# A change to a kernel

A Trainium2 kernel in raw Bass. Each change is traced through the code before it is run; then its result is given, and at the end why.

## The inputs

From the reference program:

~~~python
D_MODEL = 1024
BATCH = 1
SEQ = 256
DEPTH = 2
CONV_WIDTH = D_MODEL // 2
CONV_HEADS = 8
CONV_K = 3
POOL_WIDTH = D_MODEL // 2
POOL_WINDOWS = (2, 4, 8, 16)
POOL_GROUPS = len(POOL_WINDOWS)
POOL_GROUP_DIM = POOL_WIDTH // POOL_GROUPS
MIX_WIDTH = CONV_WIDTH + POOL_WIDTH
IN_COLS = 4 * CONV_WIDTH + 2 * POOL_WIDTH
NORM_EPS = 1e-6
N_MIXERS = 4
HEAD_DIM = 64
Q_BLOCK = 128
D_FF = 2816
EPS = 1e-6
NEG = -1e30
FORCE = 1e9
NSA_HQ = 16
NSA_HKV = 4
CMP_BLOCK = 32
CMP_STRIDE = 16
CMP_HIDDEN = 256
SEL_BLOCK = 64
SEL_TOPK = 16
NSA_WINDOW = 512
NSA_IN = NSA_HQ * HEAD_DIM + 6 * NSA_HKV * HEAD_DIM + 3 * NSA_HQ
DIFF_H = 8
DIFF_IN = 3 * DIFF_H * 2 * HEAD_DIM
GDN_H = 8
GDN_DK = 128
GDN_DV = 128
GDN_CONV = 4
GDN_CHUNK = 64
GDN_QKV = GDN_H * (2 * GDN_DK + GDN_DV)
GDN_IN = GDN_QKV + 2 * GDN_H + GDN_H * GDN_DV
SWA_HQ = 16
SWA_HKV = 4
SWA_WINDOW = 128
SWA_IN = (SWA_HQ + 2 * SWA_HKV) * HEAD_DIM
f32 = jnp.float32
_drawn_inputs = setup_inputs
def setup_inputs(seed=0):
    out = dict(first_inputs(seed))
    for name, value in second_inputs(seed + 1).items():
        if name != "x":
            out[name + "_2"] = value
    return out
def setup_inputs(seed=0):
    import zlib
    import numpy as np
    out = dict(_drawn_inputs(seed))
    spreads = {}
    factors = {'g_post': 2.785,
     'ffn1_norm_2': 5.364,
     'mix_norm_2': 3.338,
     'ffn2_norm_2': 6.351,
     'nsa_q_norm_2': 8.0,
     'nsa_k_norm_2': 8.0,
     'nsa_cmp_pos_2': 8.0,
     'diff_q_norm_2': 5.885,
     'diff_k_norm_2': 7.162,
     'diff_subln_2': 7.621}
    for name, (base, spread) in spreads.items():
        noise = np.random.default_rng([zlib.crc32(name.encode()), seed]).standard_normal(out[name].shape)
        drawn = base * np.exp(spread * noise) if base else spread * noise
        out[name] = __import__('jax').numpy.asarray(drawn.astype(out[name].dtype))
    for name, factor in factors.items():
        out[name] = (out[name] * factor).astype(out[name].dtype)
    return out
~~~

## The kernel

This version passes the check below. Parts that the changes do not touch are left out, as marked.

~~~python
import math
from contextlib import ExitStack
import concourse.bass as bass
from concourse import mybir
from concourse.alu_op_type import AluOpType as ALU
F32 = mybir.dt.float32
F32R = mybir.dt.float32r
I32 = mybir.dt.int32
ACT = mybir.ActivationFunctionType
AX = mybir.AxisListType
P = 128
T = 256
TT = T // P
D = 1024
KD = D // P
# ... lines 16 to 20 left out
DFF = 2816
NPAIR = DFF // 256
DH = 64
HQ = 16
HKV = 4
G = HQ // HKV
CMP_HIDDEN = 256
CMP_TILES = 32 * DH // P
NCMP = T // 16 - 1
# ... lines 30 to 33 left out
RAW = 3
SPL = 3
LEAD = SPL - 1
CH = 2048
CC = 256
A_GPRE, A_GPOST, A_F1, A_MIX, A_F2, A_POOL, A_CONV, A_N = 0, 16, 32, 48, 64, 80, 88, 112
B_BADA, B_POS, B_NQ, B_NK, B_DQ, B_DK, B_SUB, B_N = 0, 48, 80, 81, 84, 85, 86, 87
IN1_ORDER = [8, 9, 0, 1, 4, 5, 10, 11, 6, 7, 2, 3]
DIFF_ORDER = [0, 4, 1, 5, 8, 2, 6, 9, 3, 7, 10, 11]
NHP = DIFF_H // 2
SEED = 0x5F3759DF - 0x400000 - 2 ** 31
# ... lines 45 to 51 stand in the diff
NSA_ORDER = [6, 8, 0, 10, 7, 1, 9, 4, 2, 5, 3]
N_NSA_SQ = 1 + HKV
ENTRY_FFN = {0: 0, 1: 2, 2: 3, 3: 5}
ENTRY_NSA, ENTRY_DIFF = 1, 4
# ... lines 56 to 59 left out
        self.sem, self.n, self.it, self.per = sem, 0, None, 0
# ... lines 61 to 65 left out
        return n if self.it is None else n + self.it * self.per
def stream_items():
    def pair(f):
        return [("pair", f, half) for half in range(2)]
# ... lines 70 to 86 stand in the diff
        if n in GATE_CHUNKS:
            items.append(side.pop(0))
    items += [("w", "out1", 1, c) for c in OUT1_ORDER]
    def ffn(q):
        got = []
        for j in range(NPAIR):
            got += [("w", "fin", q, j, 0), ("w", "fin", q, j, 1)]
            if j:
                got.append(("w", "fout", q, j - 1))
        return got + [("w", "fout", q, NPAIR - 1)]
    items += ffn(0)
    items += [("w", "nsa", c) for c in NSA_ORDER[:10]]
    items += [("w", "cmp", 0, half) for half in range(2)]
    items += [("w", "nsa", NSA_ORDER[10])]
    items += [("w", "cmp", 1, half) for half in range(2)]
    items += [("w", "nsao", c) for c in range(4)]
    items += ffn(1) + ffn(2)
    items += [("w", "diff", c) for c in DIFF_ORDER]
    items += [("w", "diffo", c) for c in range(4)]
    items += ffn(3)
    return items
def two_blocks_kernel(nc, a, out):
    ctx = ExitStack()
    with ctx:
        def sb(name, shape, dt=F32):
            return ctx.enter_context(nc.sbuf_tensor(name, shape, dt))
        def sem(name):
            return ctx.enter_context(nc.semaphore(name))
        x = sb("x", [P, TT, D])
        xn = sb("xn", [P, TT, D])
        proj = sb("proj", [P, 2 * 3072])
        pf = proj[:, :].rearrange("p (k t) -> p k t", t=T)
        raw = sb("raw", [P, RAW, CH])
        whi = sb("whi", [P, SPL, CH], F32R)
        wlo = sb("wlo", [P, SPL, CH], F32R)
        hT = sb("hT", [P, 2, KD, T], F32R)
        hT_hi, hT_lo = hT[:, 0], hT[:, 1]
        sT_hi = sb("sT_hi", [P, KD, T], F32R)
        sT_lo = sb("sT_lo", [P, KD, T], F32R)
# ... lines 126 to 129 left out
        dist = sb("dist", [P, T])
        dist_c = sb("dist_c", [P, TT, NCMP])
        ident = sb("ident", [P, P])
        ones = sb("ones", [P, P])
        colA = sb("colA", [P, A_N])
        colB = sb("colB", [P, B_N])
# ... lines 136 to 140 left out
        cact = sb("cact", [P, KD])
        mod = sb("mod", [P, 24])
        gain1 = sb("gain1", [P, 2, KD])
        shift1 = sb("shift1", [P, 2, KD])
        gate_col = sb("gate_col", [P, KD])
# ... lines 146 to 156 left out
        region = sb("region", [P, 7 * 1024])
        acc_ada = region[:, 0:3072]
        diag = xn[:, 0, :]
        rowsA = region[:, 5120:5120 + P]
# ... lines 161 to 167 stand in the diff
        p0 = proj[:, 16 * T:20 * T].rearrange("p (t n) -> p t n", t=TT)
        z1 = region[:, 6144:7168].rearrange("p (g t) -> p g t", t=T)
        win0 = bias[:, 8:12, :]
        win1 = bias[:, 12:14, :].rearrange("p h n -> p (h n)").rearrange("p (g t) -> p g t", t=P)
        v1 = scratch[:, 0:1024].rearrange("p (g t) -> p g t", t=T)
        silu_a = region[:, 4096:5120].rearrange("p (b n) -> p b n", b=2)
        sact = region[:, 5120:5632]
        h1 = region[:, 5120:7168].rearrange("p (k t) -> p k t", t=T)
        rdiag = xn[:, 0, 0:T]
        rsB = xn[:, 1, 0:T]
        qT = region[:, 0:2048].rearrange("p (h t) -> p h t", t=T)
        kT = region[:, 2048:4096].rearrange("p (h t) -> p h t", t=T)
        sc = region[:, 4096:7168].rearrange("p (b n) -> p b n", b=3)
        pT = scratch.rearrange("p (b n) -> p b n", b=2)
        dsq = pT[:, :, 512:1024]
        cmpR = xn[:, 0, 512:992].rearrange("p (m n) -> p m n", m=CMP_TILES)
# ... lines 184 to 196 left out
        sel = dist[0:HKV * NCMP, 0:240].rearrange("p (f m) -> p f m", f=2)
        vmask = sb("vmask", [8 * NCMP, 8])
        gates = sb("gates", [P, TT, NGATE])
        gatesT = region[0:NGATE, 6144:6144 + T]
# ... lines 201 to 203 left out
        rowsC = cmp_small[0:KD, 0:P]
        otmp = region[:, 6144:6656]
        wtmp = proj[:, wt0:wt0 + 512]
        whi_f, hT_hi_f, sT_hi_f, cmp_hi_f = (v.bitcast(F32) for v in (whi[:, :, :], hT_hi, sT_hi[:, :, :], cmp_hi))
        acc = ctx.enter_context(nc.psum_tensor("acc", [P, 8, 512], F32))
        raw_landed = [sem(f"raw_landed{i}") for i in range(RAW)]
        params_landed = sem("params_landed")
# ... lines 211 to 213 left out
        consts_ready = sem("consts_ready")
# ... lines 215 to 217 left out
        raw_done = sem("raw_done")
# ... lines 219 to 243 left out
        win_ready = sem("win_ready")
        early_landed = sem("early_landed")
        early_ps = sem("early_ps")
        early_cols = sem("early_cols")
# ... lines 248 to 254 stand in the diff
        rows_done = sem("rows_done")
        u_ps = sem("u_ps")
        u_ready = sem("u_ready")
        z_ready = sem("z_ready")
# ... lines 259 to 318 left out
        items = stream_items()
# ... lines 320 to 328 left out
        def source(item):
            if item[0] == "pair":
                f, half = item[1:]
# ... lines 332 to 376 left out
        def gain_at(e):
            return (A_F1, A_MIX, A_F2, A_F1 + KD, A_MIX + KD, A_F2 + KD)[e]
# ... lines 379 to 384 left out
        def transfers(r):
            return 2 if items[r][0] == "pair" else 1
        def landed_value(r, it=0):
            return it * (16 * 6 // RAW) + sum(transfers(q) for q in range(r % RAW, r + 1, RAW)) * 16
        block = ctx.enter_context(nc.Block())
        @block.sync
        def _(sp):
            def load(r):
                if r >= RAW:
                    sp.wait_ge(raw_done, r - RAW + 1)
                src = source(items[r])
                if items[r][0] == "pair":
                    for s in range(2):
                        sp.dma_start(raw_view(r % RAW, src)[:, :, s, :], src[:, :, s, :]).then_inc(raw_landed[r % RAW], 16)
                    return
                sp.dma_start(raw_view(r % RAW, src), src).then_inc(raw_landed[r % RAW], 16)
            def ffn_loads(q, r0):
# ... lines 402 to 405 left out
                with sp.Fori(0, 4) as it:
                    for c in range(6):
                        r, j = r0 + 5 + c, 2 + c // 3
                        sp.wait_ge(raw_done, it * 6 + (r - RAW + 1))
                        if c % 3 < 2:
                            src = w_in_v[:, :, bass.ds(it * (2 * CC) + ((c % 3) * DFF + j * CC), CC)]
                            dst = raw_view(r % RAW, w_in_v[:, :, 0:CC])
                        else:
                            src = w_out_v[:, bass.ds(it * 2 + (j - 1), 1)].rearrange("p c k n -> p (c k) n")
                            dst = raw_view(r % RAW, w_out_v[:, 0])
                        sp.dma_start(dst, src).then_inc(raw_landed[r % RAW], 16)
# ... lines 417 to 419 left out
            while r < len(items):
                if items[r][1] == "fin":
                    ffn_loads(items[r][2], r)
# ... lines 423 to 433 left out
        def _(pool):
            steps = Tally(pool_step)
            def step(ins):
                pool.wait_ge(pool_step, steps.add(ins))
            step(nc.gpsimd.memset(power[:, :], -0.5))
            step(nc.gpsimd.memset(ident[:, :], 0.0))
            step(nc.gpsimd.affine_select(out=ident[:, :], in_=ident[:, :], compare_op=ALU.not_equal, fill=1.0,
                                         base=0, pattern=[[-1, P]], channel_multiplier=1))
# ... lines 442 to 468 stand in the diff
                nc.gpsimd.tensor_tensor(rs[:, at:at + 1], ms[:, at:at + 1], power[:, 0:1], ALU.pow).then_inc(rs_ready, 1)
            def inverse_halves(n, at):
                pool.wait_ge(ss_ready, n + 1)
# ... lines 472 to 477 left out
            def inverse_x(e):
                for tt in range(TT):
# ... lines 480 to 482 left out
                    step(nc.gpsimd.tensor_tensor(rsx[:, tt:tt + 1], mean, power[:, 0:1], ALU.pow))
                    step(nc.gpsimd.tensor_scalar(rsx[:, 2 + tt:3 + tt], rsx[:, tt:tt + 1], 0.5, None, ALU.mult))
                    if e not in (ENTRY_NSA, ENTRY_DIFF):
# ... lines 486 to 495 stand in the diff
                    step(nc.gpsimd.memset(m, 1.0 / w))
                    step(nc.gpsimd.affine_select(out=m, in_=m, compare_op=ALU.is_ge, fill=0.0, base=0,
                                                 pattern=[[1, T]], channel_multiplier=-1))
                    step(nc.gpsimd.affine_select(out=m, in_=m, compare_op=ALU.is_ge, fill=0.0, base=w - 1,
                                                 pattern=[[-1, T]], channel_multiplier=1))
                    step(nc.gpsimd.tensor_tensor(win1[:, g, :], m[:, 0:P], ident[:, :], ALU.subtract))
            def count_windows():
                pool.wait_ge(colsd_ready, 1)
                for g in range(4):
                    m = win0[:, g, :]
                    step(nc.gpsimd.tensor_tensor(m[:, 0:16], m[:, 0:16], count_fix[:, g, :], ALU.mult))
# ... lines 507 to 512 stand in the diff
            pool.dma_start(w2[:, :, :, :], a["nsa_cmp_w2_2"][0].rearrange("v (k p) d -> p v k d", p=P))\
               .then_inc(wsmall_landed, 16)
            pool.dma_start(lam[:, :, :], a["diff_lambda_2"][0].partition_broadcast(P)).then_inc(wsmall_landed, 16)
            count_windows()
            for n, at in enumerate((2, 0, 3, 1)):
# ... lines 518 to 522 left out
            for h in range(HQ):
                slope = 2.0 ** (-0.5 * (h + 1))
                step(nc.gpsimd.tensor_scalar(bias[:, h, :], dist[:, :], -slope, None, ALU.mult))
                step(nc.gpsimd.affine_select(out=bias[:, h, :], in_=bias[:, h, :], compare_op=ALU.is_ge,
                                             fill=NEG, base=P, pattern=[[-1, T]], channel_multiplier=1))
                step(nc.gpsimd.tensor_scalar(bias_c[:, :, h, :], dist_c[:, :, :], -slope, None, ALU.mult))
                step(nc.gpsimd.affine_select(out=bias_c[:, :, h, :], in_=bias_c[:, :, h, :], compare_op=ALU.is_ge,
                                             fill=NEG, base=-31, pattern=[[P, TT], [-16, NCMP]],
                                             channel_multiplier=1))
            step(nc.gpsimd.memset(kblk[:, :, :], 0.0))
            step(nc.gpsimd.memset(sel[:, :, :], 0.0))
            for f in range(2):
                v = sel[:, f, :].rearrange("p (j g n) -> p j g n", j=2, g=G)
                step(nc.gpsimd.affine_select(out=v, in_=v, compare_op=ALU.not_equal, fill=1.0, base=-2 * NCMP * f,
                                             pattern=[[-NCMP, 2], [0, G], [-1, NCMP]], channel_multiplier=1))
            step(nc.gpsimd.memset(vmask[:, :], 1.0))
            step(nc.gpsimd.affine_select(out=vmask[:, :], in_=vmask[:, :], compare_op=ALU.is_ge, fill=0.0, base=0,
                                         pattern=[[-NCMP, 8]], channel_multiplier=1))
            step(nc.gpsimd.affine_select(out=vmask[:, :], in_=vmask[:, :], compare_op=ALU.is_ge, fill=0.0,
                                         base=NCMP - 1, pattern=[[NCMP, 8]], channel_multiplier=-1))
            step(nc.gpsimd.memset(dist_c[:, :, :], 1.0))
            nc.gpsimd.affine_select(out=dist_c[:, :, :], in_=dist_c[:, :, :], compare_op=ALU.is_ge, fill=0.0,
                                    base=-31, pattern=[[P, TT], [-16, NCMP]],
                                    channel_multiplier=1).then_inc(bias_ready, 1)
# ... lines 547 to 625 left out
        def _(act):
            steps = Tally(act_step)
            def step(ins):
                act.wait_ge(act_step, steps.value(steps.add(ins)))
# ... lines 630 to 635 left out
            def split_hi(w, it=0, n=CH):
                r = w_raw[w]
                act.wait_ge(raw_landed[r % RAW], landed_value(r, it))
                if w >= SPL:
                    act.wait_ge(chunk_used, it * 6 + (w - SPL + 1))
                nc.scalar.activation(whi[:, w % SPL, 0:n], raw[:, r % RAW, 0:n], ACT.Copy).then_inc(hi_ready, 1)
            def split_to(w):
                while split_at[0] <= min(w, NW - 1):
                    split_hi(split_at[0], n=size(items[w_raw[split_at[0]]]))
                    split_at[0] += 1
            def sumsq_block(tt):
# ... lines 647 to 649 left out
                act.sem_inc(ss_ready, 1)
            def sumsq_tile(e, tt):
# ... lines 652 to 654 left out
                act.sem_inc(ss_ready, 1)
# ... lines 656 to 666 left out
            def to_features(l, tt=None, hf=None):
                b = turn_base(l, 1)
                for kt in range(KD) if hf is None else range(4 * hf, 4 * hf + 4):
# ... lines 670 to 672 left out
                    if tt is None:
                        src = acc[:, kt // 4:kt // 4 + b + 1:b, ks]
                        dst = h1[:, kt, :].rearrange("p (t n) -> p t n", t=TT)
                    else:
                        src, dst = acc[:, b * tt + kt // 4, ks], h1[:, kt, tt * P:(tt + 1) * P]
                    nc.scalar.activation(dst, src, ACT.Identity, bias=shift1[:, l, kt:kt + 1],
                                         scale=gain1[:, l, kt:kt + 1]).then_inc(feat_hi, 1)
            def ffn(q):
# ... lines 681 to 694 left out
                def silu_tokens():
# ... lines 696 to 702 left out
                    act.sem_inc(scaled, 1)
                    act.sem_inc(silu_ready, 1)
# ... lines 705 to 752 left out
            nc.scalar.activation(cact[:, :], acc[:, 7, 0:KD], ACT.Silu).then_inc(cact_ready, 1)
            nc.scalar.activation(lam_s[:, 7:8], acc[:, 7, 0:1], ACT.Copy).then_inc(silu_ready, 1)
            def square_x(tt):
                step(nc.scalar.activation(scratch[:, tt * D:(tt + 1) * D], x[:, tt, :], ACT.Square,
                                          scale=D ** -0.5, accum_out=stat[:, tt:tt + 1]))
                act.sem_inc(ss_ready, 1)
# ... lines 759 to 773 left out
            def evict_cols(n, bank):
                c = COLS1[n][0]
# ... lines 776 to 783 left out
            def taps(l):
                act.wait_ge(z_ready, l + 1)
                tap = A_CONV + 12 * l + 8
# ... lines 787 to 789 left out
            def gate_diag(l):
                act.wait_ge(gate_col_ready, l + 1)
                for kt in range(KD):
# ... lines 793 to 801 left out
            square_x(1)
            act.wait_ge(rs_ready, 1)
            nc.scalar.activation(xn[:, 0, :], x[:, 0, :], ACT.Copy, scale=rs[:, 0:1]).then_inc(xn0_ready, 1)
            for hf in range(2):
# ... lines 806 to 813 stand in the diff
            split_to(3)
            features(2)
            split_to(4)
# ... lines 817 to 825 stand in the diff
            evict_cols(0, 7)
            pool_rows(0)
            split_to(b0 + 3)
            evict_cols(1, 6)
            split_to(b0 + 4)
            evict_cols(2, 0)
            split_to(b0 + 5)
            evict_cols(3, 1)
            gate_diag(0)
            split_to(b0 + 6)
# ... lines 836 to 839 left out
            split_to(b0 + 7)
            gate_row_out(0)
            evict_cols(5, 3)
            for l in range(2):
# ... lines 844 to 850 left out
                for n, c in enumerate(IN1_ORDER):
# ... lines 852 to 873 left out
                for c in OUT1_ORDER[:3 if l else 2]:
                    split_to(w_at[("out1", l, c)] + LEAD)
                for tt in range(TT):
# ... lines 877 to 882 left out
                    act.sem_inc(ss_ready, 1)
# ... lines 884 to 890 left out
            def square_y(tt, nh):
# ... lines 892 to 896 left out
                act.sem_inc(ss_ready if nh else y_squared, 1)
# ... lines 898 to 923 left out
            def square_k():
                act.wait_ge(proj_ready, 24 + 2)
                src = pj[:, :, 1536:2560].rearrange("p t (b n) -> p t b n", b=2)[:, :, :, 0:256]
                nc.scalar.activation(xn[:, :, 512:1024].rearrange("p t (b n) -> p t b n", b=2), src, ACT.Square)\
                  .then_inc(qsq_ready, 1)
            def square_q(h):
                act.wait_ge(proj_ready, 24 + NSA_ORDER.index(h) + 1)
# ... lines 931 to 980 left out
            def cmpk_square():
# ... lines 982 to 984 left out
                act.sem_inc(cmpk_sq, 1)
            def copy_kblk():
                act.wait_ge(kcn_ps, 1)
                act.wait_ge(bias_ready, 1)
                for e in range(2):
                    half = slice(e * DH, (e + 1) * DH)
                    nc.scalar.activation(kblk[half, :, e * NCMP:(e + 1) * NCMP],
                                         acc[half, 4, 384:384 + HKV * NCMP].rearrange("p (h n) -> p h n", h=HKV),
                                         ACT.Copy, scale=colB[half, B_NK:B_NK + 1]).then_inc(cmp_sb, 1)
# ... lines 994 to 1207 left out
        def _(dve):
            steps = Tally(dve_step)
            def step(ins):
                dve.wait_ge(dve_step, steps.value(steps.add(ins)))
            raw_at = [0]
            def split_lo(r, n, w, it=0):
                dve.wait_ge(hi_ready, it * 6 + (w + 1))
                nc.vector.tensor_tensor(wlo[:, w % SPL, 0:n], raw[:, r % RAW, 0:n], whi_f[:, w % SPL, 0:n],
                                        ALU.subtract).then_inc(raw_done, 1)
# ... lines 1217 to 1221 left out
            def accumulate_ada(r, kind, l, c):
                dve.wait_ge(raw_landed[r % RAW], landed_value(r))
                if kind == "ada":
                    add_row(acc_ada[:, 0:2 * D], raw[:, r % RAW, :], c).then_inc(raw_done, 1)
                else:
# ... lines 1227 to 1230 left out
                    add_row(dst, raw[:, r % RAW, D:2 * D], 2 * c + 1).then_inc(raw_done, 1)
                dve.wait_ge(raw_done, r + 1)
                if (kind, c) == ("gate", 3) or (kind, l, c) == ("ada", 1, KD - 1):
                    dve.sem_inc(ada_ready, 1)
# ... lines 1235 to 1285 left out
            def ffn(q):
# ... lines 1287 to 1338 left out
                raw_at[0] = r0 + 29 + LEAD
# ... lines 1340 to 1344 left out
            def ada_chunks(n):
                for _ in range(n):
                    accumulate_ada(raw_at[0], *items[raw_at[0]])
                    raw_at[0] += 1
            def row_lo(n):
                for _ in range(n):
# ... lines 1351 to 1363 stand in the diff
                    r = raw_at[0]
                    dve.wait_ge(raw_landed[r % RAW], landed_value(r))
                    for k in range(4):
                        ins = add_row(dst, raw[:, r % RAW, k * 512:(k + 1) * 512].rearrange("p (s n) -> p s n", s=2),
                                      4 * half + k)
                        if k < 3:
                            step(ins)
                    ins.then_inc(raw_done, 1)
                    raw_at[0] += 1
                    dve.wait_ge(raw_done, raw_at[0])
                dve.sem_inc(pair_sums, 1)
            def pair_modulation(f):
                dve.wait_ge(pair_ps, f + 1)
# ... lines 1377 to 1383 left out
                dve.sem_inc(pair_ready, 1)
# ... lines 1385 to 1390 left out
            dve.wait_ge(consts_ready, 1)
            step(nc.vector.reciprocal(pos1[:, :], pos1[:, :]))
            for g, w in enumerate(WINDOWS):
                step(nc.vector.tensor_scalar(count_fix[:, g, :], pos1[:, :], float(w), 1.0, ALU.mult, ALU.max))
            dve.sem_inc(colsd_ready, 1)
            dve.wait_ge(early_ps, 1)
            steps.add(nc.vector.tensor_copy(colA[:, 0:A_GPOST], acc[:, 7, 16:32]))
            step(nc.vector.tensor_copy(colB[:, 0:B_POS], acc[:, 7, 32:32 + B_POS]))
            dve.sem_inc(early_cols, 1)
            dve.wait_ge(cact_ready, 1)
            dve.wait_ge(rs_ready, 2)
            nc.vector.tensor_scalar(xn[:, 1, :], x[:, 1, :], rs[:, 1:2], None, ALU.mult).then_inc(xn_ready, 1)
            for hf in range(2):
# ... lines 1404 to 1414 stand in the diff
            features_lo(1)
            add_pair(2)
            row_lo(1)
            pair_modulation(2)
            row_lo(1)
            features_lo(2)
            add_pair(3)
            row_lo(1)
            pair_modulation(3)
            features_lo(3)
            row_lo(2)
            dve.wait_ge(cols_ready, 1)
            steps.add(nc.vector.tensor_copy(colA[:, A_GPOST:A_N], acc[:, 7, 128 + A_GPOST:128 + A_N]))
            step(nc.vector.tensor_copy(colB[:, B_POS:B_N], acc[:, 7, 256 + B_POS:256 + B_N]))
            nc.vector.memset(otmp[:, 0:1], 0.0).then_inc(gated, 1)
            nc.vector.memset(otmp[:, 1:2], 0.0).then_inc(scaled, 1)
            step(nc.vector.tensor_scalar(gq[:, 0:1], colB[:, B_NQ:B_NQ + 1], DH ** -0.5, None, ALU.mult))
            step(nc.vector.tensor_scalar(gq[:, 1:2], colB[:, B_DQ:B_DQ + 1], DH ** -0.5, None, ALU.mult))
            step(nc.vector.tensor_scalar(gsub[:, :], colB[:, B_SUB:B_SUB + 1], 1.0 - LAM_INIT, None, ALU.mult))
            dve.sem_inc(colsd_ready, 1)
            def modulation(l, part):
                dve.wait_ge(mod_ps, 2 * l + part)
                if part == 0:
# ... lines 1438 to 1442 left out
                    dve.sem_inc(diag_ready, 1)
                else:
                    step(nc.vector.tensor_tensor(mod[:, 16:24], acc[:, 4, 16:24],
                                                 colB[:, 24 * l + 16:24 * l + 24], ALU.add))
                    nc.vector.tensor_tensor(gate_col[:, :], mod[:, 16:24],
                                            colA[:, A_GPOST + 8 * l:A_GPOST + 8 * l + 8], ALU.mult)\
                      .then_inc(gate_col_ready, 1)
                    dve.sem_inc(diag_ready, 2)
# ... lines 1451 to 1454 left out
            def pooled_y(l):
                dve.wait_ge(mixed_ps, l + 1)
                for g in range(4):
                    step(nc.vector.scalar_tensor_tensor(
                        out=y1[:, 4 + g, :], in0=acc[:, 6 + g // 2, (g % 2) * T:(g % 2) * T + T],
                        scalar=colA[:, A_POOL + 4 * l + g:A_POOL + 4 * l + g + 1], in1=pf[:, 20 + g, :],
                        op0=ALU.mult, op1=ALU.mult))
                    if g % 2:
                        dve.sem_inc(y_ready, 1)
# ... lines 1464 to 1469 left out
            def convolve(l):
                tap = A_CONV + 12 * l
# ... lines 1472 to 1478 left out
            for l in range(2):
                if l == 0:
                    b0 = w_at[("in1", 0, COLS1[0][0])]
# ... lines 1482 to 1496 left out
                else:
                    for tt in range(TT):
                        for hf in range(2):
                            if (tt, hf) == (0, 1):
                                normalise(1, 6)
                            dve.wait_ge(feat_hi, KD + KD * tt + 4 * hf + 4)
# ... lines 1503 to 1579 left out
            def combine(p):
# ... lines 1581 to 1583 left out
                if s[0] == "cmp":
                    half, tt = s[1:]
# ... lines 1586 to 1597 left out
                rv = rw[:, 0:4]
# ... lines 1599 to 1674 left out
            def build_cmp(kv, r):
                dve.wait_ge(kc_ps, 2 * kv + r + 1)
                for e in range(2):
                    half = slice(e * DH, (e + 1) * DH)
# ... lines 1679 to 1686 left out
                cols = slice(2 * NCMP * r, 2 * NCMP * (r + 1))
# ... lines 1688 to 1696 left out
            def gates_ready():
# ... lines 1698 to 1700 left out
                dve.sem_inc(gexp_ready, 1)
# ... lines 1702 to 1818 left out
            def evict_k(hp):
                dve.wait_ge(qk_turned, 2 * hp + 2)
                nc.vector.tensor_scalar(kT[:, 2 * hp:2 * hp + 2, :], acc[:, 3, :].rearrange("p (h t) -> p h t", h=2),
                                        colB[:, B_DK:B_DK + 1], None, ALU.mult).then_inc(qk_dve, 1)
# ... lines 1823 to 1933 left out
        def _(pe):
# ... lines 1935 to 1956 left out
            def chunk_ready(w, it=0):
                pe.wait_ge(raw_done, it * 6 + (w_raw[w] + 1))
# ... lines 1959 to 1986 left out
            def pooled_pair(l):
                w = w_at[("in1", l, IN1_ORDER[0])]
                b0, b1 = pair_bank(l, 0), pair_bank(l, 1)
# ... lines 1990 to 1992 left out
                for tt in range(TT):
                    for hf in range(2):
                        kts = range(4 * hf, 4 * hf + 4)
                        pe.wait_ge(feat_ready, KD + 2 * tt + hf + 1)
# ... lines 1997 to 2005 left out
                tokens_part(w + 1, ob[:, 1, :], 1, range(KD), high=False).then_inc(chunk_used, 1)
# ... lines 2007 to 2019 left out
            def token_half(w, bank, tt, n=CC, entry=None):
# ... lines 2021 to 2025 left out
                for kt in range(KD):
# ... lines 2027 to 2032 left out
                    ins = nc.tensor.matmul(o, hT_lo[:, kt, ts], hi[:, kt, :], start=False, stop=kt == KD - 1)
                if tt == 1:
                    ins.then_inc(chunk_used, 1)
            def out_chunk(w, kts, start, stop):
                s = w % SPL
                hi = whi[:, s, :].rearrange("p (k n) -> p k n", k=2)
                lo = wlo[:, s, :].rearrange("p (k n) -> p k n", k=2)
# ... lines 2040 to 2052 left out
            def out_pair(w_a, kts_a, ready_a, w_b, kts_b, ready_b, entry=None, tile_first=False):
                def part(w, kts, tt, nh):
                    hi = whi[:, w % SPL, :].rearrange("p (k n) -> p k n", k=2)
                    lo = wlo[:, w % SPL, :].rearrange("p (k n) -> p k n", k=2)
# ... lines 2057 to 2080 left out
            pe.wait_ge(consts_ready, 3)
            pe.wait_ge(c_landed, 16)
            nc.tensor.transpose(acc[:, 7, 0:KD], rowsC[:, :], ident[0:KD, 0:KD]).then_inc(c_ps, 1)
            pe.wait_ge(early_landed, 32)
            pe.wait_ge(silu_ready, 1)
            nc.tensor.transpose(acc[:, 7, 16:32], rowsA[0:A_GPOST, :], ident[0:A_GPOST, 0:A_GPOST])
            nc.tensor.transpose(acc[:, 7, 32:32 + B_POS], rowsB[0:B_POS, :], ident[0:B_POS, 0:B_POS]).then_inc(early_ps, 1)
            def turn_params():
                pe.wait_ge(params_landed, 16 * N_PARAMS)
# ... lines 2090 to 2113 stand in the diff
                                           start=True, stop=True)
                ins.then_inc(pair_ps, 1)
            def row_high(kt, low):
                w = w_at[("row", kt)]
                hi = whi[:, w % SPL, 0:ROWN]
                src = hT_lo if low else hT_hi
                if low:
                    pe.wait_ge(feat_ready, kt + 1)
                else:
                    pe.wait_ge(feat_hi, kt + 1)
                    pe.wait_ge(hi_ready, w + 1)
                for tt in range(TT):
                    nc.tensor.matmul(acc[:, 4 + tt, :], src[:, kt, tt * P:(tt + 1) * P], hi[:, CW:2 * CW],
                                     start=kt == 0 and not low, stop=False)
                for c, b in ROW_GATES:
                    for ft in range(2):
                        at = (c - 6) * CC + ft * P
                        nc.tensor.matmul(acc[:, b, ft * T:(ft + 1) * T], hi[:, at:at + P], src[:, kt, :],
                                         start=False, stop=False)
            def row_low(kt):
                w = w_at[("row", kt)]
                lo = wlo[:, w % SPL, 0:ROWN]
# ... lines 2136 to 2145 left out
            def row_last(kt):
                w = w_at[("row", kt)]
                hi, lo = whi[:, w % SPL, 0:ROWN], wlo[:, w % SPL, 0:ROWN]
# ... lines 2149 to 2164 left out
                pe.sem_inc(chunk_used, 1)
# ... lines 2166 to 2179 left out
            def spread_gate(l):
                pe.wait_ge(gdiag_ready, l + 1)
                for nh in range(2):
                    ins = nc.tensor.matmul(acc[:, 4 + nh, :], ones[:, :], diag[:, nh * 512:(nh + 1) * 512],
                                           start=True, stop=True)
                ins.then_inc(gate_ps, 1)
            def sum_modulation(l, part):
                pe.wait_ge(ada_ready, 2 * l + part)
                b = 4 if part else 3
                for j in (range(0, 16) if part == 0 else range(16, 24)):
                    ins = nc.tensor.matmul(acc[:, b, j:j + 1], acc_ada[:, j * P:(j + 1) * P], ones[:, 0:1],
                                           start=True, stop=True)
                ins.then_inc(mod_ps, 1)
            def clear_gates():
# ... lines 2194 to 2213 stand in the diff
            row_low(2)
            row_high(3, False)
            sum_pair(2)
            row_high(3, True)
            row_low(3)
            row_high(4, False)
# ... lines 2220 to 2228 stand in the diff
            row_last(7)
            def cols1(n):
                c, bank = COLS1[n]
                chunk_ready(w_at[("in1", 0, c)])
# ... lines 2233 to 2248 left out
            for l in range(2):
# ... lines 2250 to 2252 left out
                for n, c in enumerate(IN1_ORDER):
# ... lines 2254 to 2270 left out
                for n, c in enumerate(OUT1_ORDER[:2]):
                    w = w_at[("out1", l, c)]
# ... lines 2273 to 2275 left out
                c, d = OUT1_ORDER[2:]
                out_pair(w_at[("out1", l, c)], [2 * c, 2 * c + 1], (s_ready, n_s + 3),
                         w_at[("out1", l, d)], [2 * d, 2 * d + 1], (s_ready, n_s + 4),
# ... lines 2279 to 2282 left out
            def ffn(q, n_s):
                e = ENTRY_FFN[q]
                w0 = w_at[("fin", q, 0, 0)]
                def in_chunk(j, half, it=0):
                    w = w0 + pair_at(j) + half
                    chunk_ready(w, it)
                    pe.wait_ge(gated if half else scaled, it * 2 + (NPAIR * q + j + 1))
                    cols_by_both(w, 2 * half)
# ... lines 2291 to 2418 left out
            def turn_kc(kv, r):
                pe.wait_ge(proj_ready, 24 + NSA_ORDER.index(4 + kv) + 1)
# ... lines 2421 to 2430 left out
            def nsa_scores(p):
                s = nsa_steps[p]
                n = nk(s)
                if s[0] == "cmp":
# ... lines 2435 to 2437 left out
                    for p4 in range(4):
                        pair = 4 * s[1] + p4
# ... lines 2440 to 2449 left out
                for m in range(4):
                    tt, h = s[2], 4 * s[1] + m
                    e, slot = m % 2, m // 2
                    half = slice(e * DH, (e + 1) * DH)
# ... lines 2454 to 2706 left out
            def diff_scores(hp, tt):
# ... lines 2708 to 2712 left out
                for h in range(2):
                    for e in range(2):
                        half = slice(e * DH, (e + 1) * DH)
# ... lines 2716 to 2841 left out
N_PARAMS = 16
# ... lines 2843 to 2863 left out
~~~

## The check

Each version is built for the chip and then run in the instruction-level simulator with its race detector on. The run must end, and the outputs must be finite and agree with the reference within bounds. A version can fail by a data race, a semaphore race, a deadlock, NaN or inf, wrong values, a read of memory that it has not written, or a refusal by the build. The simulator fills memory that was never written with NaN and refuses most reads of bytes that still belong to an earlier tile.

## Change 1, to the kernel above

~~~diff
--- before.py
+++ after.py
@@ -45,7 +45,6 @@
 OUT1_ORDER = [2, 3, 0, 1]
 GATE_CHUNKS = (2, 3, 4, 5)
 NPAIRS = KD // 2
-PE_PAIRS = 2
 ROW0, ROWN = 3 * CW, 3 * CW
 ROW_GATES = ((6, 0), (7, 1), (10, 2), (11, 3))
 COLS1 = ((0, 7), (1, 6), (4, 0), (5, 1), (2, 2), (3, 3))
@@ -70,17 +69,12 @@
     def rows(*kts):
         return [("w", "row", kt) for kt in kts]
     items = pair(0) + rows(0) + pair(1) + rows(1, 2) + pair(2) + rows(3, 4) + pair(3) + rows(5, 6, 7)
-    side = {0: [("gate", 0, 1)], 1: [("gate", 0, 2)], 2: [("gate", 0, 3)], 3: [("ada", 1, 1)], 4: [("ada", 1, 2)]}
-    items.append(("gate", 0, 0))
-    for n, (c, _) in enumerate(COLS1):
-        items.append(("w", "in1", 0, c))
-        if n == 0:
-            items.append(("ada", 1, 0))
-        items += side.get(n, [])
-    for n, c in enumerate(OUT1_ORDER):
-        items.append(("w", "out1", 0, c))
-        items += {0: [("ada", 1, 3)], 1: [("ada", 1, 4), ("ada", 1, 5)], 2: [("ada", 1, 6)],
-                  3: [("ada", 1, 7)]}[n]
+    cols = [("w", "in1", 0, c) for c, _ in COLS1]
+    outs = [("w", "out1", 0, c) for c in OUT1_ORDER]
+    gate = [("gate", 0, c) for c in range(4)]
+    ada = [("ada", 1, kt) for kt in range(KD)]
+    items += cols[0:2] + gate[0:2] + cols[2:3] + gate[2:4] + cols[3:4] + ada[0:2] + cols[4:5] + ada[2:4] + cols[5:6]
+    items += ada[4:6] + outs[0:1] + ada[6:7] + outs[1:2] + ada[7:8] + outs[2:4]
     side = [("gate", 1, c) for c in range(4)]
     for n, c in enumerate(IN1_ORDER):
         items.append(("w", "in1", 1, c))
@@ -161,7 +155,7 @@
         rowsB = region[:, 5120 + P:5120 + 2 * P]
         y1 = region[:, 3072:5120].rearrange("p (k t) -> p k t", t=T)
         acc_pair = region[:, 0:2 * 512].rearrange("p (f s n) -> p f s n", f=2, s=2)
-        zeros = region[:, 2048:2048 + P]
+        zeros = wlo[:, SPL - 1, 0:512]
         xT = region[:, 3072:5120].rearrange("p (k t) -> p k t", t=T)
         h_pair = region[:, 6144:7168].rearrange("p (f k t) -> p f k t", f=2, k=2)
         pooled = region[:, 5120:6144].rearrange("p (g t) -> p g t", t=T)
@@ -248,7 +242,6 @@
         xT_ready = sem("xT_ready")
         xT0_ready = sem("xT0_ready")
         xn0_ready = sem("xn0_ready")
-        pair_used = sem("pair_used")
         pair_sums = sem("pair_sums")
         pair_ps = sem("pair_ps")
         pair_ready = sem("pair_ready")
@@ -442,27 +435,7 @@
             nc.gpsimd.iota(pos1[:, :], pattern=[[1, 16]], base=1, channel_multiplier=0,
                            allow_small_or_imprecise_dtypes=True).then_inc(consts_ready, 1)
             nc.gpsimd.memset(ones[:, :], 1.0).then_inc(consts_ready, 1)
-            nc.gpsimd.memset(zeros[:, :], 0.0).then_inc(consts_ready, 1)
-            for at, name in ((A_GPOST, "g_post"), (A_F1, "ffn1_norm_2"), (A_MIX, "mix_norm_2"),
-                             (A_F2, "ffn2_norm_2")):
-                pool.dma_start(rowsA[at:at + 16, :], a[name].rearrange("l (k p) -> (l k) p", p=P))\
-                    .then_inc(params_landed, 16)
-            pool.dma_start(rowsA[A_POOL:A_CONV, :], a["pool_scale"].rearrange("l (k p) -> (l k) p", p=P))\
-               .then_inc(params_landed, 16)
-            pool.dma_start(rowsA[A_CONV:A_N, :], a["w_conv"].rearrange("l j (k p) -> (l j k) p", p=P))\
-               .then_inc(params_landed, 16)
-            pool.dma_start(rowsB[B_POS:B_NQ, :], a["nsa_cmp_pos_2"][0].rearrange("v (m j) d -> (v m) (j d)", j=2))\
-               .then_inc(params_landed, 16)
-            n_params = 7
-            for c in range(2):
-                for at, name, n in ((B_NQ, "nsa_q_norm_2", 1), (B_NK, "nsa_k_norm_2", 3), (B_DQ, "diff_q_norm_2", 1),
-                                    (B_DK, "diff_k_norm_2", 1)):
-                    src = a[name][0] if n == 3 else a[name]
-                    pool.dma_start(rowsB[at:at + n, c * DH:(c + 1) * DH], src).then_inc(params_landed, 16)
-                    n_params += 1
-            pool.dma_start(rowsB[B_SUB:B_N, :], a["diff_subln_2"]).then_inc(params_landed, 16)
-            n_params += 1
-            assert n_params == N_PARAMS
+            nc.gpsimd.memset(zeros.bitcast(F32), 0.0).then_inc(consts_ready, 1)
             def inverse_col(n, at):
                 pool.wait_ge(ss_ready, n + 1)
                 step(nc.gpsimd.tensor_scalar(ms[:, at:at + 1], stat[:, at:at + 1], EPS, None, ALU.add))
@@ -486,10 +459,6 @@
                         step(nc.gpsimd.tensor_scalar(rdiag[:, tt * P:(tt + 1) * P], ident[:, :], rsx[:, tt:tt + 1],
                                                      None, ALU.mult))
                     pool.sem_inc(rs_ready, 1)
-            step(nc.gpsimd.iota(dist[:, :], pattern=[[-1, T]], base=P, channel_multiplier=1,
-                                allow_small_or_imprecise_dtypes=True))
-            step(nc.gpsimd.iota(dist_c[:, :, :], pattern=[[P, TT], [-16, NCMP]], base=-31, channel_multiplier=1,
-                                allow_small_or_imprecise_dtypes=True))
             def windows():
                 for g, w in enumerate(WINDOWS):
                     m = win0[:, g, :]
@@ -507,6 +476,30 @@
                     step(nc.gpsimd.tensor_tensor(m[:, 0:P], m[:, 0:P], ident[:, :], ALU.subtract))
                 pool.sem_inc(win_ready, 1)
             inverse_rms(0)
+            for at, name in ((A_GPOST, "g_post"), (A_F1, "ffn1_norm_2"), (A_MIX, "mix_norm_2"),
+                             (A_F2, "ffn2_norm_2")):
+                pool.dma_start(rowsA[at:at + 16, :], a[name].rearrange("l (k p) -> (l k) p", p=P))\
+                    .then_inc(params_landed, 16)
+            pool.dma_start(rowsA[A_POOL:A_CONV, :], a["pool_scale"].rearrange("l (k p) -> (l k) p", p=P))\
+               .then_inc(params_landed, 16)
+            pool.dma_start(rowsA[A_CONV:A_N, :], a["w_conv"].rearrange("l j (k p) -> (l j k) p", p=P))\
+               .then_inc(params_landed, 16)
+            pool.dma_start(rowsB[B_POS:B_NQ, :], a["nsa_cmp_pos_2"][0].rearrange("v (m j) d -> (v m) (j d)", j=2))\
+               .then_inc(params_landed, 16)
+            n_params = 7
+            for c in range(2):
+                for at, name, n in ((B_NQ, "nsa_q_norm_2", 1), (B_NK, "nsa_k_norm_2", 3), (B_DQ, "diff_q_norm_2", 1),
+                                    (B_DK, "diff_k_norm_2", 1)):
+                    src = a[name][0] if n == 3 else a[name]
+                    pool.dma_start(rowsB[at:at + n, c * DH:(c + 1) * DH], src).then_inc(params_landed, 16)
+                    n_params += 1
+            pool.dma_start(rowsB[B_SUB:B_N, :], a["diff_subln_2"]).then_inc(params_landed, 16)
+            n_params += 1
+            assert n_params == N_PARAMS
+            step(nc.gpsimd.iota(dist[:, :], pattern=[[-1, T]], base=P, channel_multiplier=1,
+                                allow_small_or_imprecise_dtypes=True))
+            step(nc.gpsimd.iota(dist_c[:, :, :], pattern=[[P, TT], [-16, NCMP]], base=-31, channel_multiplier=1,
+                                allow_small_or_imprecise_dtypes=True))
             windows()
             pool.wait_ge(raw_done, 2 * NPAIRS + KD)
             pool.dma_start(wpool[:, :, :, :], a["w_pool"].rearrange("l g c d -> c l g d")).then_inc(wsmall_landed, 16)
@@ -806,8 +799,8 @@
                 act.wait_ge(turned, 1 + hf)
                 nc.scalar.activation(turn_bank(xT, 0, hf), acc[:, hf, :].rearrange("p (k t) -> p k t", t=P), ACT.Copy)\
                   .then_inc(xT0_ready, 1)
+            split_to(0)
             features(0)
-            split_to(0)
             split_to(1)
             features(1)
             split_to(2)
@@ -817,9 +810,10 @@
             split_to(5)
             features(3)
             b0 = w_at[("in1", 0, COLS1[0][0])]
-            split_to(b0 + 1)
+            split_to(b0)
             act.wait_ge(rows_done, 1)
             nc.scalar.activation(p0[:, :, :], acc[:, 4:6, :], ACT.Copy).then_inc(proj_ready, 2)
+            split_to(b0 + 1)
             for c, b in ROW_GATES:
                 evict_row_gates(c, b)
             split_to(b0 + 2)
@@ -1351,13 +1345,6 @@
                     r = raw_at[0]
                     split_lo(r, ROWN, w_raw.index(r))
                     raw_at[0] += 1
-            def pass_pair():
-                for _ in range(2):
-                    if raw_at[0]:
-                        dve.wait_ge(raw_done, raw_at[0])
-                    raw_at[0] += 1
-                    dve.wait_ge(pair_used, raw_at[0] if raw_at[0] < 3 else raw_at[0] - 1)
-                    dve.sem_inc(raw_done, 1)
             def add_pair(f):
                 dst = acc_pair[:, f % 2, :, :]
                 for half in range(2):
@@ -1404,11 +1391,11 @@
                 dve.wait_ge(turned, 3 + hf)
                 nc.vector.tensor_copy(turn_bank(xT, 1, hf), acc[:, 2 + hf, :].rearrange("p (k t) -> p k t", t=P))\
                   .then_inc(xT_ready, 1)
-            pass_pair()
+            add_pair(0)
+            row_lo(1)
             pair_modulation(0)
             features_lo(0)
-            row_lo(1)
-            pass_pair()
+            add_pair(1)
             row_lo(1)
             pair_modulation(1)
             row_lo(1)
@@ -2090,24 +2077,8 @@
                 pe.wait_ge(early_cols, 1)
                 nc.tensor.transpose(acc[:, 7, 128:128 + A_N], rowsA[0:A_N, :], ident[0:A_N, 0:A_N])
                 nc.tensor.transpose(acc[:, 7, 256:256 + B_N], rowsB[0:B_N, :], ident[0:B_N, 0:B_N]).then_inc(cols_ready, 1)
-            def pair_product(f, half):
-                r = items.index(("pair", f, half))
-                pe.wait_ge(raw_landed[r % RAW], landed_value(r))
-                rv = raw[:, r % RAW, :].rearrange("p (k s n) -> p k s n", k=4, s=2)
-                if half == 0:
-                    nc.tensor.matmul(acc[:, 6, 4 * f:4 * f + 4], zeros[:, :], ones[:, 0:4], start=True, stop=False)
-                for j in range(4):
-                    for k in range(4):
-                        kt = 4 * half + k
-                        ins = nc.tensor.matmul(acc[:, 6, 4 * f + j:4 * f + j + 1],
-                                               rv[:, k, j // 2, (j % 2) * P:(j % 2 + 1) * P], cact[:, kt:kt + 1],
-                                               start=False, stop=j == 3 and kt == KD - 1)
-                ins.then_inc(pair_used, 1)
-                if half:
-                    pe.wait_ge(pair_used, 2 * f + 2)
-                    pe.sem_inc(pair_ps, 1)
             def sum_pair(f):
-                pe.wait_ge(pair_sums, f - PE_PAIRS + 1)
+                pe.wait_ge(pair_sums, f + 1)
                 for j in range(4):
                     ins = nc.tensor.matmul(acc[:, 6, 4 * f + j:4 * f + j + 1],
                                            acc_pair[:, f % 2, j // 2, (j % 2) * P:(j % 2 + 1) * P], ones[:, 0:1],
@@ -2194,20 +2165,21 @@
                 pe.wait_ge(xT_ready, 2)
                 pe.wait_ge(xT0_ready, 2)
                 for _, b in ROW_GATES:
-                    nc.tensor.matmul(acc[:, b, :], zeros[:, :], xn[:, 1, 0:512], start=True, stop=False)
-            pair_product(0, 0)
+                    nc.tensor.matmul(acc[:, b, :], zeros[:, 0:P], zeros[:, :], start=True, stop=False)
+            def keep_clock(n):
+                for _ in range(n):
+                    nc.tensor.matmul(acc[:, 5, :], ones[:, :], xn[:, 1, 0:512], start=True, stop=True)
             turn(0, 0)
             turn(0, 1)
-            pair_product(0, 1)
             clear_gates()
+            sum_pair(0)
+            keep_clock(1)
             row_high(0, False)
             row_high(0, True)
-            pair_product(1, 0)
             row_low(0)
-            pair_product(1, 1)
-            turn_params()
             row_high(1, False)
             row_high(1, True)
+            sum_pair(1)
             row_low(1)
             row_high(2, False)
             row_high(2, True)
@@ -2220,9 +2192,10 @@
             row_high(4, True)
             row_low(4)
             row_high(5, False)
+            row_high(5, True)
             sum_pair(3)
-            row_high(5, True)
             row_low(5)
+            turn_params()
             row_high(6, False)
             row_high(6, True)
             row_low(6)
~~~

### Trace

1. The diff, hunk by hunk.
 - `PE_PAIRS` goes.
 - The stream after `rows(5, 6, 7)` is reordered: col0, col1, gate0-1, col2, gate2-3, col3, ada0-1, col4, ada2-3, col5, ada4-5, out, ada6, out, ada7, out, out.
 - `zeros` moves from `region` (F32, 128 columns) to `wlo[:, 2, 0:512]` (F32R).
 - `pair_used`, `pass_pair` and `pair_product` go.
 - The pool parameter DMAs and the `dist`/`dist_c` iotas move after `inverse_rms(0)`.
 - ACT runs `split_to(0)` before `features(0)`, and moves `split_to(b0 + 1)` after the `p0` copy.
 - DVE uses `add_pair(0)` and `add_pair(1)`, with `row_lo(1)` ahead of `pair_modulation(0)`.
 - PE: `sum_pair` waits for `f + 1`, `clear_gates` uses `zeros` twice, `keep_clock` writes bank 5, and `turn_params` moves after `row_low(5)`.

2. Stream numbers. Items 0,1 pair0; 2 w0; 3,4 pair1; 5,6 w1,w2; 7,8 pair2; 9,10 w3,w4; 11,12 pair3; 13-15 w5-w7; 16,17 w8,w9. DVE consumes add_pair(0), w0, add_pair(1), w1, w2, add_pair(2), w3, w4, add_pair(3), w5, w6, w7. That is the stream order, with raw_done = 16 at the end, matching the pool's `2 * NPAIRS + KD` = 16.

3. Does DVE's early w0 starve? `split_lo` waits for `hi_ready` 1. ACT now issues `split_to(0)` before `features(0)`, so w0 needs only raw slot 2 landed. With the old ACT order, `features(0)` would need `pair_modulation(0)`, which now sits behind w0; the swap removes that cycle. For w1, DVE needs hi_ready 2; ACT reaches `split_to(1)` after `features(0)`, fed by `pair_modulation(0)`, already passed. For w2, DVE has passed `pair_modulation(1)`, so `features(1)` can end and `split_to(2)` follows.

4. Pair sums on PE. `sum_pair(0)` waits for pair_sums 1, incremented at the end of `add_pair(0)`. DVE reached that after its xT copies, which need only the turns. PE's `clear_gates` waits xT_ready 2 and xT0_ready 2, both produced earlier. `sum_pair(1)` waits for 2; `add_pair(1)` follows `features_lo(0)`, with no need of later PE work. PE's `row_high(1, ...)` before it uses kt 1, from pair 0. `sum_pair(3)` now follows `row_high(5, True)`, which needs feat_ready 6; `features_lo(2)` precedes `add_pair(3)` on DVE. No cycle.

5. Buffer reuse of `acc_pair[f % 2]`. `add_pair(2)` rewrites half 0 after `pair_modulation(0)` waited for pair_ps 1, set by the last matmul of `sum_pair(0)`. `add_pair(3)` follows `pair_modulation(1)` likewise. Writes inside one `add_pair` are separated by `step(ins)` for k < 3 and by the raw_done wait after k = 3. At half 0 of pair 0 that wait is raw_done 1, at half 1 it is 2.

6. Bank 6: can PE write pair 1 while DVE reads pair 0? pair_sums 2 comes after `pair_modulation(0)` in DVE's queue, whose closing `pair_ready` increment has its inner steps left out; the same function closes pairs 2 and 3, where `sum_pair(3)` depends equally on pair 2's reads. The in-between `features_lo(0)` and eight add instructions with waits complete after those reads. `start=True, stop=True` clears bits only, and nothing accumulates across matmuls in bank 6 now.

7. `zeros` in `wlo` slot 2. Memset by Pool raises consts_ready to 3 (iota, ones, zeros), and PE waits for 3 before anything. The bytes are therefore written before `clear_gates`. Who overwrites them? w2's `split_lo`. Its only printed wait is hi_ready 3; ACT's `split_hi` for w2 adds no chunk_used wait, as `w >= SPL` is false. Could DVE write while PE still reads? DVE must first pass `pair_modulation(0)`, waiting for pair_ps 1; that increment sits on a matmul issued after the `clear_gates` matmuls. The Trainium skill's TensorE page states that MATMULs start and complete in program order, so the reads are finished. The Pool memset against the DVE write is ordered by the same chain.

8. Operand legality. Both operands of the clear are F32R from one tile, stationary 128 columns, moving 512, output one bank. The memset uses `zeros.bitcast(F32)`, the same bytes; zero needs no rounding. Whether the build demands a rounding producer for F32R is not printed, and the Trainium skill does not say. 0 × 0 gives 0 and sets the bits, so the later `start=False` gate matmuls add onto 0.

9. `keep_clock(1)` writes bank 5 from F32 `ones` and `xn[:, 1, 0:512]`. `xn[:, 1]` was written before xT_ready 2. Bank 5 has no earlier reader; the next writer is PE's own `row_high(0)` with `start=kt == 0`, overwriting. The result is discarded without a collision.

10. Moved parameters. The count is 4+1+1+1+8+1 = 16 = N_PARAMS. `inverse_rms(0)` needs only ACT's squares. DMAs fill partitions 16+ of `rowsA` and 48+ of `rowsB`, disjoint from the early rows. `turn_params` comes after `row_low(5)`; DVE waits cols_ready only after w6 and w7. w6 needs chunk_used 4 and w7 needs 5, given by `row_low(3)` and `row_low(4)`, ahead of `turn_params`. Bank 7's early columns were read before early_cols, which PE waits for. `pooled` over `rowsA` is filled only after rows work that follows `turn_params` in PE's queue. `dist` and `dist_c` are first used by Pool after the moved iotas.

11. ACT tail. `split_to(b0)` ends with w8, slot 2, chunk_used 6 from `row_low(5)`. w9 needs 7 from `row_low(6)`, before rows_done. Item 16 loads at raw_done 14, item 17 at 15. DVE splits w8 after its colA/colB copies, so PE's `cols1(0)` into bank 7, waiting for raw_done 17, follows those reads.

12. Gate and ada order. gate3 still precedes col3, as before, so ada_ready 1 arrives no later relative to the columns than before. Ada7 precedes the last two out chunks. Each kind still starts at c = 0 and there are 4 + 8 side items, so later item numbers are unchanged. Gate data no longer shares bytes with `zeros`. How DVE walks items 16 on (lines 1482 to 1496) is left out; a fixed pattern of `ada_chunks` counts would not fit the new order, while a walk driven by `items` would. No printed line settles this.

13. Weighing. All printed chains close. The riskiest new access is w2's write over `zeros`, closed by `dve.wait_ge(pair_ps, f + 1)` behind in-order matmuls. Remaining doubt lies in the unprinted DVE walk and in the F32R memset. The forecast is a pass.

Verdict before the run: it passes the check (chance of passing: 82 in 100).

### Result

The version passed the check.

## Why change 1 passed

A near version deadlocked:

~~~text
DeadlockException: Deadlock detected!
simulate(): machine quiescent with 9 timeline(s) still parked — deadlock:
  Core 0: DVE waits for ACT, ACT waits for DVE.
  The program has branches, so an instruction said to be still to come may never run.
  Core 0: DVE is stuck at I-2562 (TensorTensor, kernel.py:1209): hi_ready (Sem110) is 0 and must be >= 1. ACT I-1121 (Activation, kernel.py:634) would add 1, but comes 5 instructions after I-1113, where ACT is stuck; 128 more instructions would add to it.
[cut]
~~~

From that version to this one:

~~~diff
--- before.py
+++ after.py
@@ -800,6 +800,6 @@
                 nc.scalar.activation(turn_bank(xT, 0, hf), acc[:, hf, :].rearrange("p (k t) -> p k t", t=P), ACT.Copy)\
                   .then_inc(xT0_ready, 1)
+            split_to(0)
             features(0)
-            split_to(0)
             split_to(1)
             features(1)
~~~

The place that could most easily have broken is the start of the row stream. DVE now runs `add_pair(0)`, `row_lo(1)`, `pair_modulation(0)`, so its first `split_lo` waits on `hi_ready` >= 1 before the modulation of pair 0 exists. ACT supplies that count in `split_hi` for w0. What keeps it right is `split_to(0)` standing ahead of `features(0)`: w0 is item 2 and, being below `SPL`, needs only its raw slot landed.

The near version swaps those two ACT lines. Its message has DVE stuck at a TensorTensor, `hi_ready` 0 where 1 is needed, and the Activation that would add 1 coming 5 instructions after I-1113, where ACT is stuck. That stall is likely the wait in `features(0)` for `pair_ready`, which `pair_modulation(0)` raises behind the blocked split; the body of `features` is left out, but the message says that ACT waits for DVE.

The kernel before the change also had `features(0)` first. It was safe because DVE ran `pair_modulation(0)` and `features_lo(0)` before `row_lo(1)`.

The deciding rule comes from the code and the message: each engine here runs its stream in order, so a wait cannot be met by an increment that sits behind a wait for work that the waiter does only after its own wait.

The trace in hindsight. Step 3 decided it: it names the swap and says that with the old ACT order `features(0)` would need the modulation "behind w0", which is the near version's deadlock. The recounts hold: `raw_done` 16 after the rows, `chunk_used` 4 and 5 for w6 and w7, 6 and 7 for w8 and w9, 16 parameter transfers, `zeros` rewritten first by w2.

Step 6 leans on the left-out body of `pair_modulation`, step 3 on that of `features`, and step 12 on the left-out DVE walk from item 16. The pass settles, for the build and simulator, the two doubts left open: that walk fits the new order, and the F32R `zeros` filled through a bitcast is accepted. The chip was not run.

To carry over. When one engine's wait on another is moved ahead of the work that the other engine waits for, walk both queues from the start and check that the awaited increment is issued before the other engine's own wait back.
